# A change to a kernel

A Trainium2 kernel in raw Bass. Each change is traced through the code before it is run; then its result is given, and at the end why.

## The inputs

From the reference program:

~~~python
D_MODEL = 1024
BATCH = 1
SEQ = 1024
DEPTH = 1
MIX_WIDTH = D_MODEL
RWKV_WIDTH = MIX_WIDTH // 2
RWKV_HEAD_DIM = 64
RWKV_HEADS = RWKV_WIDTH // RWKV_HEAD_DIM
RWKV_DECAY_LORA = 64
RWKV_AAA_LORA = 64
RWKV_GATE_LORA = 128
RWKV_GN_EPS = 64e-5
GLA_WIDTH = MIX_WIDTH - RWKV_WIDTH
GLA_HEADS = 4
GLA_DV = GLA_WIDTH // GLA_HEADS
GLA_DK = GLA_DV // 2
GLA_KEY_WIDTH = GLA_HEADS * GLA_DK
GLA_GATE_LORA = 16
GLA_GATE_TEMP = 16.0
GLA_CHUNK = 64
CONV_WIDTH = 3
PLE_DIM = 256
D_FF = -(-8 * D_MODEL // (3 * 256)) * 256
NORM_EPS = 1e-6
RWKV_SPLITS = (RWKV_WIDTH, 2 * RWKV_WIDTH, 3 * RWKV_WIDTH,
               3 * RWKV_WIDTH + 2 * RWKV_DECAY_LORA,
               3 * RWKV_WIDTH + 2 * RWKV_DECAY_LORA + RWKV_AAA_LORA)
RWKV_IN_WIDTH = RWKV_SPLITS[-1] + RWKV_GATE_LORA
GLA_SPLITS = (2 * GLA_KEY_WIDTH + GLA_WIDTH, 2 * GLA_KEY_WIDTH + 2 * GLA_WIDTH)
GLA_IN_WIDTH = GLA_SPLITS[-1] + 2 * GLA_GATE_LORA
IN_WIDTH = RWKV_IN_WIDTH + GLA_IN_WIDTH
GRID_W = 64
def setup_inputs(seed=0):
    out = dict(first_inputs(seed))
    for name, value in second_inputs(seed + 1).items():
        if name != "x":
            out[name + "_2"] = value
    return out
def setup_inputs(seed=0):
    import zlib
    import numpy as np
    out = dict(_drawn_inputs(seed))
    spreads = {}
    factors = {'rwkv_ln_b': 5.857,
     'gla_a_up': 3.0,
     'ple_gate_b': 8.0,
     'ctx_2': 6.264,
     'c_ctx_2': 3.003,
     'b_ada_2': 3.407,
     'norm1_g_2': 8.0,
     'norm2_g_2': 22.074,
     'dw_bias_2': 36.919,
     'conv_ln_g_2': 51.803,
     'conv_ln_b_2': 47.371,
     'rpb_2': 25.1,
     'final_g_2': 21.769}
    for name, (base, spread) in spreads.items():
        noise = np.random.default_rng([zlib.crc32(name.encode()), seed]).standard_normal(out[name].shape)
        drawn = base * np.exp(spread * noise) if base else spread * noise
        out[name] = __import__('jax').numpy.asarray(drawn.astype(out[name].dtype))
    for name, factor in factors.items():
        out[name] = (out[name] * factor).astype(out[name].dtype)
    return out
~~~

## The kernel

This version passes the check below. Parts that the changes do not touch are left out, as marked.

~~~python
import math
from contextlib import ExitStack
import numpy as np
import concourse.bass as bass
from concourse import mybir
F32 = mybir.dt.float32
F32R = mybir.dt.float32r
ALU = mybir.AluOpType
ACTF = mybir.ActivationFunctionType
AX = mybir.AxisListType
PART = 128
TOK = 1024
HALF = 512
D = 1024
DC = D // PART
CH = 64
NBLK = TOK // PART
# ... lines 18 to 25 left out
DFF = 2816
DFF2 = 4096
CTX = 256
HEADS = 8
GRID = 64
# ... lines 31 to 36 stand in the diff
DECAY = -math.exp(-0.5)
def constants():
    c = {}
    f = np.float32
    c["ident"] = np.eye(PART, dtype=f)
    t = np.arange(PART)
    same = (t[:, None] // CH) == (t[None, :] // CH)
# ... lines 44 to 49 left out
        ps, pq = pos[:, None], pos[None, :]
# ... lines 51 to 83 left out
    tok = np.arange(TOK)
    ch = np.arange(64)
    p = np.where((ch < 32)[:, None], (tok // GRID)[None, :], (tok % GRID)[None, :]).astype(f)
# ... lines 87 to 91 left out
    cs = np.clip(np.arange(GRID) - WIN_C // 2, 0, GRID - WIN_C)
    inside = (np.arange(GRID)[None, :] >= cs[:, None]) & (np.arange(GRID)[None, :] < cs[:, None] + WIN_C)
# ... lines 94 to 98 left out
        self.sem, self.step, self.n, self.at = nc.alloc_semaphore(name), step, 0, {}
    def one(self, *name):
        self.n += 1
        if name:
            self.at[name] = self.n
        return self.sem, self.step
# ... lines 105 to 117 left out
    def wait_ge(self, *marks):
        for counter, n in marks:
            if counter.real and n > self.seen.get(counter, 0):
                self.seen[counter] = n
                self.e.wait_ge(counter.sem, n * counter.step)
# ... lines 123 to 130 left out
def blk(n):
    return slice(n * PART, (n + 1) * PART)
def rep(ap, n):
    return ap.unsqueeze(1).to_broadcast([ap.shape[0], n] + list(ap.shape[1:]))
# ... lines 135 to 138 left out
H01 = [slice(0, 64), slice(64, 128)]
class Columns:
    def __init__(self):
        self.rows, self.at, self.n = [], {}, 0
    def add(self, name, ap2d):
        self.at[name] = self.n
# ... lines 145 to 150 left out
class Kernel:
    def __init__(self, nc, ins, out):
# ... lines 153 to 158 left out
        self.sp = self.engine("sp", nc.sync)
        self.engines = (self.pe, self.act, self.dve, self.pool, self.sp)
        self.t_misc, self.t_h, self.t_st, self.t_in = (self.transfer(n) for n in ("t_misc", "t_h", "t_st", "t_in"))
        self.t_n, self.t_z, self.t_keep = (self.transfer(n) for n in ("t_n", "t_z", "t_keep"))
        self.t_k, self.t_r = ([self.transfer(f"{n}{k}") for k in range(8)] for n in ("t_k", "t_r"))
        self.t_b = [self.transfer(f"t_b{k}") for k in range(4)]
        self.t_lat = [self.transfer(f"t_lat{k}") for k in range(2)]
# ... lines 166 to 171 stand in the diff
        self.ps = nc.alloc_psum_tensor("ps", [PART, 8, HALF], F32)
        self.room, self.made, self.also = 0, 0, {}
        self.dram = {}
        for n, shape in (("h", (NBLK, PART, D)), ("rows", (4, D)), ("la", (NBLK, PART, 512)), ("sg", (2, NBLK + 1, PART, RW)), ("lo", (3, PART, TOK)),
                         ("nd", (2, LANES, PART, CH)), ("zd", (2, 8, 4, 2, 2, 16, 16)), ("v", (PART, 4, TOK)), ("y_gla", (PART, 4, TOK)),
                         ("rpb", (HEADS, RPB_R, GRID, PART))):
            self.dram[n] = nc.dram_tensor(f"{n}_dram", shape, F32, kind="Internal").ap()
# ... lines 179 to 182 left out
    def transfer(self, name):
        t = Count(self.nc, name, 16)
        self.counters.append(t)
        return t
    def sb(self, name, shape, dt=F32):
# ... lines 188 to 191 left out
        t = self.nc.alloc_sbuf_tensor_at(f"{name}_{self.made}", shape, dt, offset=self.base + self.room)
# ... lines 193 to 201 left out
        at = self.cols_at[name] + k
# ... lines 203 to 238 left out
        self.columns, self.cols_at, self.nt = c, c.at, -(-c.n // PART)
# ... lines 240 to 246 left out
        self.rows = sb("rows", [PART, self.nt, PART])
# ... lines 248 to 250 left out
    def plan_block1(self):
# ... lines 252 to 301 left out
        self.rp = sb("b_rp", [HEADS * RPB_R, PART])
# ... lines 303 to 307 left out
        put = self.put
# ... lines 309 to 343 left out
    def put(self, kb, name, shape, dt=F32):
        self.room = self.r0 + int(1024 * kb)
        return self.sb(name, shape, dt)
    def plan_tail(self):
        put, wide, rows = self.put, [PART, DC, TOK], [PART, NBLK, D]
        hf, row = [PART, DC, HALF], [PART, D]
        self.o_w, self.o_wh, self.ys = put(32, "o_w", [PART, DC, D]), put(140, "o_wh", [PART, DC, D], F32R), put(172, "ys_h", wide, F32R)
        self.o_wl, self.ys_l = put(32, "o_wl", [PART, DC, D], F32R), put(0, "ys_l", wide, F32R)
        self.H = put(64, "H", rows)
# ... lines 353 to 365 left out
        self.Yc, self.VVe, self.q, self.qr = put(32, "Yc", [PART, 4, TOK]), put(48, "VVe", [PART, NBLK, RW]), put(64, "q", [PART, 4, TOK]), put(80, "qr", [PART, 4, TOK])
        self.hc = [put(80, "hc_h", [PART, DC, CTX], F32R), put(88, "hc_l", [PART, DC, CTX], F32R)]
        self.cw = [[put(at + 4 * k, "cw", row, dt) for k in range(2)] for at, dt in ((96, F32), (112, F32R), (104, F32R))]
        self.kr, self.cp = put(152, "kr", [PART, 4, TOK]), put(168, "cp", [PART, 4, TOK + TAPS - 1])
        self.glu, self.vcT = put(184.5, "glu", [PART, TOK]), put(201, "vcT", [PART, CTX])
        self.vT = [self.glu, put(188.5, "vT", [PART, TOK])]
        self.kc, self.vc, self.crow, self.swap = put(192.5, "kc", [PART, 4, CTX]), put(196.5, "vc", [PART, 2, RW]), put(192.5, "crow", [PART, 2, D]), put(200.5, "swap", [PART, PART])
# ... lines 373 to 378 stand in the diff
        self.PT, self.ob = put(184, "PT", [PART, 12 * PART]), [put(28 + 2 * k, "ob", [PART, 8, CH]) for k in range(2)]
        self.o2_w, self.o2_h, self.y2_h, self.H2 = put(112, "o2_w", [PART, DC, D]), put(0, "o2_h", [PART, DC, D], F32R), put(64, "y2_h", wide, F32R), put(152, "H2", rows)
        self.o2_l, self.Ya_l, self.Yc_l = put(112, "o2_l", [PART, DC, D], F32R), put(96, "Ya_l", [PART, 4, TOK], F32R), put(32, "Yc_l", [PART, 4, TOK], F32R)
        self.g1_row, self.hs_b, self.g7 = put(144, "g1_row", row), put(148, "hs_b", row), put(200, "g7", row)
# ... lines 383 to 472 left out
    def split_load_sp(self, tag, ring, blocks, j, low=None):
        sp, w = self.sp, blocks[j]
        if j >= 2:
            sp.wait_ge((low or self.dve)[tag, "wl", j - 2])
        kc, m = w.shape[0] // PART, w.shape[1]
        sp.e.dma_start(ring[0][j % 2][:, 0:kc * m].rearrange("p (c n) -> p c n", c=kc), w.rearrange("(c p) n -> p c n", p=PART)) \
            .then_inc(*self.t_w[j % 2].one(tag, "w", j))
    def third_load_sp(self, tag, ring, blocks, j):
        sp, w = self.sp, blocks[j]
        if j >= 3:
            sp.wait_ge(self.pe[tag, j - 3])
        kc, m = w.shape[0] // PART, w.shape[1]
# ... lines 485 to 512 left out
    def split_pe(self, tag, ring, blocks, x, evac, order, ready={}, after={}, low=None):
        pe, ps, begun = self.pe, self.ps, set()
        for j, h in order:
            kc, m = blocks[j].shape[0] // PART, blocks[j].shape[1]
# ... lines 517 to 540 left out
    def rsqrt_dve(self, tag, n, sums, op0, c0, op1=None, c1=None, src=None, dst=None):
# ... lines 542 to 544 left out
        dve.c.tensor_scalar(v, self.ps[:, 4, 0:n] if src is None else src, c0, c1, op0, op1 if op1 is not None else ALU.bypass).then_inc(*dve.one(tag, "v"))
# ... lines 546 to 550 left out
        dve.c.tensor_tensor(y if dst is None else dst, y, t, ALU.mult).then_inc(*dve.one(tag, "y"))
# ... lines 552 to 571 left out
    def setup_sp(self):
        sp = self.sp
        sp.e.dma_start(self.ident[:], self.i["k_ident"]).then_inc(*self.t_misc.one("ident"))
        sp.wait_ge(self.dve["zeroed"])
        for at, k, src in self.columns.rows:
            sp.e.dma_start(self.rows[at % PART:at % PART + k, at // PART, 0:src.shape[1]], src).then_inc(*self.t_misc.one("rows"))
# ... lines 578 to 616 left out
        dve, at = self.dve, self.cols_at["norm_mix_pre"]
# ... lines 618 to 632 left out
    def gla_in_sp(self):
        sp, i, blocks = self.sp, self.i, self.gla_blocks()
# ... lines 635 to 648 left out
        sp.e.dma_start(self.rp[:, 48:48 + RPB_C], i["rpb_2"].rearrange("a h r c -> (a h r) c")).then_inc(*self.t_st.one("rp"))
        for j in range(5, 7):
            self.split_load_sp("g", self.w, blocks, j)
        sp.wait_ge(self.t_st["rp"])
        sp.e.dma_start(self.dram["rpb"].rearrange("h r q c -> (h r) q c"), rep(self.rp[:], GRID)).then_inc(*self.t_h.one("rpb"))
# ... lines 654 to 656 left out
        sp.e.dma_start(self.dram["la"].rearrange("n p c -> p n c"), self.g_la[:]).then_inc(*self.t_misc.one("la"))
# ... lines 658 to 666 left out
        after = {(j, 1): (lambda t=j - 2: decays(t)) for j in range(2, 6)}
        after[0, 1] = lambda: self.over_pe("x", NBLK, self.x_w[0][:].rearrange("p a b -> p (a b)"))
# ... lines 669 to 674 left out
    def gla_in_act(self):
        act, at, blocks = self.act, self.cols_at, self.gla_blocks()
# ... lines 677 to 685 left out
        act.e.activation(two(self.g_inv[:]), self.ps[:, 6:8, :], ACTF.Copy).then_inc(*act.one("x_inv"))
        act.wait_ge(act["cc"])
        hs = (slice(0, NBLK // 2), slice(NBLK // 2, NBLK))
        for j in range(13):
# ... lines 690 to 698 left out
            if j == 4:
                act.c.activation(self.g_qkv[:, 0:2, :], self.g_qkv[:, 0:2, :], ACTF.Copy, scale=CH ** -0.5).then_inc(*act.one())
            if j == 7:
# ... lines 702 to 704 left out
                for n, h in enumerate(hs):
                    act.c.activation(self.g_lb[:, h], self.g_lb[:, h], ACTF.Ln, bias=1.0).then_inc(*act.one("ln", n))
# ... lines 707 to 762 left out
        sp, i, la = self.sp, self.i, self.dram["la"]
# ... lines 764 to 779 left out
        at = self.gla_chunk(u)[d] * CH
# ... lines 781 to 785 left out
    def gla_sums_pe(self, g, pr):
        pe, t = self.pe, g // 2
        pe.wait_ge(self.pool["lal", t])
        for d in range(2):
# ... lines 790 to 795 left out
            pe.e.matmul(self.ps[:, d, :], self.g_lal[t % 2][rows, d, blk(pr)], self.gsum[rows, d, :], start=False, stop=True) \
                .then_inc(*pe.one("g_sum", g, pr, d))
    def gla_scan_pe(self):
        pe, act, dve, ps = self.pe, self.act, self.dve, self.ps
# ... lines 800 to 838 left out
        pe, ps, Kb, Qs = self.pe, self.ps, self.g_Kb[n % 2], self.g_Qs[n % 2]
# ... lines 840 to 862 left out
    def gla_scan_act(self):
        pe, act, dve, ps = self.pe, self.act, self.dve, self.ps
# ... lines 865 to 868 left out
        for b in range(4):
            act.wait_ge(pe["g_VT", b])
            act.e.activation(self.g_VT[:, 2 * b:2 * b + 2].rearrange("p c l v -> p (c l v)"), ps[:, b, :], ACTF.Copy).then_inc(*act.one("g_VT", b))
        act.wait_ge(pe["g_VT", NBLK - 1])
        def exps(g, pr):
            for d in range(2):
                act.wait_ge(pe["g_sum", g, pr, d])
# ... lines 876 to 878 left out
                act.e.activation(self.g_E[g % 2][:, 2 * d + pr].rearrange("p a b -> p (a b)"), ps[:, d, :], ACTF.Exp).then_inc(*act.one("g_E", g, pr, d))
        def keys(n, d):
            act.wait_ge(pe["g_sc", n, d])
            act.e.activation(self.g_KeT[n % 2][:, L[d]], ps[:, 2 + 2 * d:4 + 2 * d, 448:512], ACTF.Copy).then_inc(*act.one("g_KeT", n, d))
        for u in range(-2, NSUB):
# ... lines 884 to 896 left out
            if 0 <= u < NBLK:
                act.wait_ge(pe["g_oo", u])
                for d in range(2):
                    act.e.activation(self.gla_out_of(u, d), self.gla_made(d), ACTF.Copy).then_inc(*act.one("g_o", u))
# ... lines 901 to 909 left out
    def gla_scan_dve(self):
        pe, act, dve, ps = self.pe, self.act, self.dve, self.ps
# ... lines 912 to 917 left out
        def scores(n, d):
# ... lines 919 to 921 left out
            dve.c.tensor_tensor(SM[:], ps[:, 2 + 2 * d:4 + 2 * d, 0:GLEV * CH + 1], rep(self.gmask[:, d], 2), ALU.mult).then_inc(*dve.one("g_sm", n, d))
# ... lines 923 to 996 left out
    def rwkv_in_sp(self):
        sp, i, blocks, sg = self.sp, self.i, self.rwkv_blocks(), self.dram["sg"]
# ... lines 999 to 1001 left out
        sp.e.dma_start(self.dram["y_gla"], self.g_o[:]).then_inc(*self.t_keep.one("y_gla"))
        for dst, src in ((self.r_hsel[:], i["k_head_sel"]), (self.r_aup[:], i["rwkv_a_up"][0]), (self.eye[:], i["k_stack_eye"])):
            sp.e.dma_start(dst, src).then_inc(*self.t_misc.one())
# ... lines 1005 to 1013 left out
        for j in range(15):
# ... lines 1015 to 1017 left out
            if j == 4:
                sp.wait_ge(self.act["r_sglo"])
                sp.e.dma_start(self.dram["lo"][2], self.r_sglo[:]).then_inc(*self.t_st.one("lo"))
            store(self.RJOBS.get((j, 1)))
            if 8 <= j < 12:
                x = j - 8
                sp.wait_ge(self.dve["r_sh", 7 + x])
                sp.e.dma_start(self.dram["v"][:, x, :], self.rkv[:, x, :]).then_inc(*self.t_k[x].one("v", x))
# ... lines 1026 to 1038 left out
        pe, act, dve, ps = self.pe, self.act, self.dve, self.ps
# ... lines 1040 to 1067 left out
        blocks, after = self.rwkv_blocks(), {}
# ... lines 1069 to 1084 left out
        for r, src in enumerate((self.gain[:, 0, :], self.mod[:, 16:24, 0], self.gain[:, 2, :], self.mod[:, 40:48, 0])):
# ... lines 1086 to 1088 left out
    def rwkv_job_act(self, kind, n):
# ... lines 1090 to 1093 left out
        elif kind == "av":
            act.wait_ge(pe["av", n])
            if n == 2:
                act.wait_ge(self.t_st["lo"], dve["k", 0])
            elif n == 3:
                act.wait_ge(dve["r_read", 14], dve["r_sh", 13])
            act.e.activation(two(self.bb[:, n, :]), self.ps[:, 6:8, :], ACTF.Sigmoid, bias=self.col("rwkv_a0", n)).then_inc(*act.one("av", n))
# ... lines 1101 to 1105 left out
        elif kind == "VT":
# ... lines 1107 to 1109 left out
            act.e.activation(self.VT[:, :, n, :], self.ps[:, 6:8, :].rearrange("p b (t c) -> p (b t) c", c=CH), ACTF.Copy).then_inc(*act.one("VT", n))
    def rwkv_in_act(self):
        act, dve, blocks = self.act, self.dve, self.rwkv_blocks()
        act.wait_ge(self.pe["xr", "over"])
        act.e.activation(two(self.r_inv[:]), self.ps[:, 6:8, :], ACTF.Copy).then_inc(*act.one("xr_inv"))
# ... lines 1115 to 1170 left out
    def rwkv_in_dve(self):
# ... lines 1172 to 1179 left out
        for j in range(15):
            dst, mu, rows = self.rwkv_dst(j)
# ... lines 1182 to 1230 left out
    def rwkv_scan_sp(self):
        sp, sg, pe, dve = self.sp, self.dram["sg"], self.pe, self.dve
# ... lines 1233 to 1253 left out
        sp.wait_ge(dve["pr", NSUB - 1])
        for dst, src in ((self.r_hones[:], i["k_head_ones"]), (self.r_hsel2[:], i["k_head_sel"]), (self.r_gup[:], i["rwkv_g_up"][0]),
                         (self.r_sglo2[:], self.dram["lo"][2])):
            sp.e.dma_start(dst, src).then_inc(*self.t_misc.one("ro"))
        sp.e.dma_start(self.r_v[:], self.dram["v"]).then_inc(*self.t_keep.one("v_back"))
        self.meet(sp, "rwkv_scan", self.t_misc["ro"], self.t_keep["v_back"])
    def hb(self, d, b, at=0):
# ... lines 1261 to 1278 left out
    def right_sides_pe(self, u):
        pe, act, dve = self.pe, self.act, self.dve
        tok = [w[0] // CH for w in self.gla_where(u // 2, u % 2)]
# ... lines 1282 to 1290 left out
    def rwkv_scan_pe(self):
        pe, act, dve, ps = self.pe, self.act, self.dve, self.ps
        for u in range(-2, NSUB):
            n, m = u + 2, u + 1
            sums = u % 2 == 0 and (u + 4) // 2 < NBLK
            if u >= 0:
                tok = [w[0] // CH for w in self.gla_where(u // 2, u % 2)]
                S, XT, AR, BKT, MM, NM = self.S[u % 2], self.XT[u % 2], self.AR[u % 3], self.BKT[u % 3], self.MM[u % 3], self.NM[u % 3]
                v = lambda l, H: self.VT[H, tok[l // 4], l % 4, :]
            if n < NSUB:
                AR_n = self.AR[n % 3]
                for w, name in ((0, "gb"), (1, "gk")):
                    for d in range(2):
                        pe.wait_ge(dve["pr", n])
# ... lines 1305 to 1371 left out
    def exps_act(self, t):
        act, pe, dve, ps = self.act, self.pe, self.dve, self.ps
        L = [slice(0, 4), slice(4, 8)]
        for d in range(2):
# ... lines 1376 to 1378 left out
            if t:
                act.wait_ge(dve["pr", 2 * t - 1])
# ... lines 1381 to 1383 left out
    def rwkv_scan_act(self):
        pe, act, dve, ps = self.pe, self.act, self.dve, self.ps
        L = [slice(0, 4), slice(4, 8)]
        for u in range(-2, NSUB):
            if u >= 0:
                for d in range(2):
                    act.wait_ge(pe["rh", u, d])
                    act.e.activation(self.Rn[:, L[d]], self.hb(d, 2), ACTF.Copy, scale=-1.0).then_inc(*act.one("Rn", u, d))
                for d in range(2):
                    act.wait_ge(pe["uu", u, d])
                    act.e.activation(self.U[:, L[d]], self.hb(d, 2, 256), ACTF.Copy).then_inc(*act.one("U", u, d))
            if 0 <= u < NSUB // 2:
                for d in range(2):
                    tok = self.gla_where(u // 2, u % 2)[d][0]
                    act.wait_ge(pe["yy", u, d])
                    act.e.activation(self.B[:, 0:4, tok:tok + CH], self.hb(d, 2), ACTF.Copy).then_inc(*act.one("y", u, d))
# ... lines 1400 to 1416 left out
                pool.e.tensor_copy(self.Z16[:, :, 1], self.eye16[:]).then_inc(*pool.one("one", n))
# ... lines 1418 to 1420 left out
    def substitute_dve(self, n, first, end):
# ... lines 1422 to 1426 left out
        def both(x, second, first, rest):
            return bass.AP(tensor=x.tensor, offset=x.offset + first, ap=[x.ap[0], [second - first, 2]] + rest)
# ... lines 1429 to 1439 left out
    def rwkv_scan_dve(self):
        pe, act, dve, ps = self.pe, self.act, self.dve, self.ps
# ... lines 1442 to 1447 left out
        def both(x, y):
            return bass.AP(tensor=x.tensor, offset=x.offset, ap=[x.ap[0], [y.offset - x.offset, 2]] + list(x.ap[1:]))
        def products(n):
            t, AR, BK, F = n // 2, self.AR[n % 3], self.BK, self.F[n % 3]
            (tok, s), (tok_b, s_b) = self.gla_where(t, n % 2)
            W, W_b = slice(tok, tok + CH), slice(tok_b, tok_b + CH)
# ... lines 1454 to 1469 left out
            dve.c.tensor_copy(lanes(self.last[:]), end).then_inc(*dve.one("pr", n))
        products(0)
        for u in range(-2, NSUB):
# ... lines 1473 to 1478 left out
            if n < NSUB:
                for w, to, name in ((0, self.NM[n % 3], "nm"), (1, self.MM[n % 3], "mm")):
                    for d in range(2):
                        dve.wait_ge(pe[("gb", "gk")[w], n, d])
                        dve.e.tensor_tensor(to[:, L[d]].rearrange("p l a b -> p l (a b)"), self.fb(d, w),
                                            rep(self.gram_mask[:, d].rearrange("p a b -> p (a b)"), 4), ALU.mult).then_inc(*dve.one(name, n, d))
# ... lines 1485 to 1488 left out
            if u >= NSUB // 2:
                for d in range(2):
                    tok = self.gla_where(u // 2, u % 2)[d][0]
                    yv = self.B[:, 0:4, tok:tok + CH]
# ... lines 1493 to 1499 left out
            if 0 <= m < NSUB:
                for d in range(2):
                    dve.wait_ge(pe["p4", m, d])
                    dve.e.tensor_tensor(self.T[:, L[d]], self.hb(d, 0), rep(self.lev_mask[:, 0, d], 4), ALU.mult).then_inc(*dve.one("t4", m, d))
            if 0 <= m < NSUB:
# ... lines 1505 to 1508 left out
                for d in range(2):
                    dve.wait_ge(pe["p5", m, d])
                    dve.e.tensor_tensor(self.T[:, L[d]], self.hb(d, 0), rep(self.lev_mask[:, 1, d], 4), ALU.mult).then_inc(*dve.one("t5", m, d))
# ... lines 1512 to 1520 left out
    def rwkv_out_sp(self):
        sp = self.sp
        sp.e.dma_start(self.B[:, 4:8, :], self.dram["y_gla"]).then_inc(*self.t_in.one("y_gla_back"))
        self.chunks_sp("o", self.o_w, "w_out")
        sp.wait_ge(self.pe["ro_sums", 3])
        self.row_sp(self.n_post, self.i["norm_mix_post"], self.t_b[0], "n_post")
        sp.wait_ge(self.pe["ro_bonus", 3])
# ... lines 1528 to 1536 stand in the diff
        self.part_act(high[:, k, :], x[:, k, :], tag, "wh", k)
    def low_in_place(self, eng, low, x, high, *name):
        eng.e.tensor_tensor(low, x, high.bitcast(F32), ALU.subtract).then_inc(*eng.one(*name))
    def head_sum_pe(self, src, base, *name):
        pe = self.pe
        for h in range(2):
            mm = pe.e.matmul(self.ps[:, base + h, :], self.r_hones[:], src[:, half(h)], start=True, stop=True)
# ... lines 1544 to 1547 left out
    def rwkv_out_pe(self):
# ... lines 1549 to 1551 left out
        def sums(c):
            pe.wait_ge(act["ro_sq", c])
            self.token_sums_pe(self.r_sq[c % 2][:], self.r_hsel2[:], 16 * c, NBLK, "ro_sums", c, bank=6)
# ... lines 1555 to 1596 left out
    def rwkv_out_act(self):
# ... lines 1598 to 1606 left out
        def wide(c):
# ... lines 1608 to 1610 left out
            act.e.activation(self.r_wide[c % 2][:].rearrange("p (b h w) -> p b h w", b=NBLK, h=2),
                             self.st[:, 1, 16 * c:16 * c + 16].rearrange("p (b h) -> p b h", h=2).unsqueeze(3).to_broadcast([PART, NBLK, 2, CH]),
                             ACTF.Copy).then_inc(*act.one("ro_wide", c))
# ... lines 1614 to 1655 left out
        pe, act, dve, ps = self.pe, self.act, self.dve, self.ps
# ... lines 1657 to 1711 left out
    def row_sp(self, dst, src, counter, name):
        self.sp.e.dma_start(dst[:], src.to_broadcast([PART, D])).then_inc(*counter.one(name))
    def square_act(self, tag, t, col, x, junk):
        act, c = self.act, slice(col + t, col + t + 1)
        act.e.activation(junk, x, ACTF.Square, accum_out=self.st[:, 0, c]).then_inc(*act.one(tag, "sq", t))
        act.wait_ge(act[tag, "sq", t])
        act.e.activation(self.st[:, 1, c], self.st[:, 0, c], ACTF.Sqrt, scale=1.0 / D, bias=self.eps[:]).then_inc(*act.one(tag, "sqrt", t))
# ... lines 1719 to 1754 left out
        sp, i = self.sp, self.i
# ... lines 1756 to 1821 left out
    def mlp_sp(self, tag, f, nblk, ups, down, first, rows=lambda: None):
        sp, pe = self.sp, self.pe
# ... lines 1824 to 1843 left out
    def part_act(self, high, x, *name):
        self.act.e.activation(high, x, ACTF.Copy).then_inc(*self.act.one(*name))
# ... lines 1846 to 1848 left out
        pe, act, dve, ps = self.pe, self.act, self.dve, self.ps
# ... lines 1850 to 1908 left out
    def up_high_act(self, tag, f, g, free=()):
        act = self.act
        act.wait_ge(self.t_w[g % 2][tag, "up", g], *free)
# ... lines 1912 to 1944 left out
    def mlp_dve(self, tag, f, nblk, finish, hidden, add, early, tail=lambda t: None):
# ... lines 1946 to 2003 left out
    def ple_sp(self):
        sp, i, pe = self.sp, self.i, self.pe
# ... lines 2006 to 2015 left out
        for t in range(NBLK):
# ... lines 2017 to 2021 left out
            sp.e.dma_start(self.dram["h"][t], self.H[:, t, :]).then_inc(*self.t_h.one("h3", t))
# ... lines 2023 to 2070 left out
    def ple_act(self):
# ... lines 2072 to 2084 left out
        for t in range(NBLK):
            act.wait_ge(pe["pp", t])
            act.e.activation(two(self.e[:, t, :]), self.bank2(t), ACTF.Copy).then_inc(*act.one("e", t))
# ... lines 2088 to 2169 left out
    def ada_act(self, q):
        act, g, k = self.act, q // DC, q % DC
        act.wait_ge(self.t_a[q % 4]["aw", q])
        for who in self.ada_whos(q):
# ... lines 2174 to 2178 left out
            act.e.activation(to[:], self.aw[q % 4][:], ACTF.Copy, scale=self.cc[:, k, who:who + 1]).then_inc(*act.one("ada", q, who))
# ... lines 2180 to 2206 left out
    def ada_gain_dve(self):
        dve, at = self.dve, self.cols_at
        for k, (g, sc, who) in enumerate((("norm1_g_2", 8, 0), ("norm1_g_2", 8, 1), ("norm2_g_2", 32, 0))):
            dve.c.scalar_tensor_tensor(out=self.gain[:, k, :], in0=self.mod[:, sc:sc + DC, who], scalar=1.0, in1=self.cols[:, at[g]:at[g] + DC],
                                       op0=ALU.add, op1=ALU.mult).then_inc(*dve.one("gain", k))
    def in2_blocks(self):
# ... lines 2213 to 2218 stand in the diff
        sp.e.dma_start(self.crow[:], i["ctx_2"].rearrange("a (n p) c -> p (a n) c", p=PART)).then_inc(*self.t_in.one("ctx"))
        sp.e.dma_start(self.swap[:], i["k_swap"]).then_inc(*self.t_misc.one("swap"))
        for j in range(2, 20):
            self.split_load_sp("u", self.cw, blocks, j, self.pool if j == 2 else self.dve)
            if j == 15:
                sp.wait_ge(pe["VV", 3])
                sp.e.dma_start(self.rope[0][:], i["k_rope_cos"]).then_inc(*self.t_misc.one())
                sp.e.dma_start(self.rope[1][:], i["k_rope_sin"]).then_inc(*self.t_misc.one("rope"))
        sp.wait_ge(dve["ln_sum"])
# ... lines 2228 to 2241 stand in the diff
        pe.wait_ge(self.dve["c", "hs", 1], self.dve["hx", NBLK - 1])
        for c in range(DC):
            for n in range(2):
                tr = pe.e.transpose(self.ps[:, 4 + c // 2, (c % 2) * CTX + n * PART:(c % 2) * CTX + (n + 1) * PART], self.crow[:, n, blk(c)], self.ident[:])
        tr.then_inc(*pe.one("c_t"))
    def context_product_pe(self, j):
# ... lines 2248 to 2252 left out
        for k in range(DC):
            for m, (a, b) in enumerate(((wh, 0), (wh, 1), (wl, 0))):
                mm = pe.e.matmul(self.ps[:, 4, 0:CTX], a[:, k, :], self.hc[b][:, k, :], start=(k == 0 and m == 0), stop=(k == DC - 1 and m == 2))
# ... lines 2256 to 2266 left out
    def swap_pe(self, c, src, base, *ready):
        pe = self.pe
        pe.wait_ge(self.t_misc["swap"], *ready)
        for h in range(2):
            mm = pe.e.matmul(self.ps[:, base + h, :], self.swap[:], src[:, half(h)], start=True, stop=True)
        mm.then_inc(*pe.one("rope", c))
    def norm_mean_pe(self):
        pe = self.pe
        pe.wait_ge(self.dve["ln_sum"], self.act["kvc", 15], self.act["VV", 3])
        for h in range(2):
            mm = pe.e.matmul(self.ps[:, 4 + h, :], self.ones[:], self.qr[:, 0, half(h)], start=True, stop=True)
        mm.then_inc(*pe.one("ln_mean"))
    def norm_sums_pe(self):
        pe = self.pe
        pe.wait_ge(self.dve["ln_sq", 3])
        for t in range(NBLK):
            mm = pe.e.matmul(self.ps[:, 4, 2 * t:2 * t + 2], self.qr[:, 1, blk(t)], self.ones[:, 0:2], start=True, stop=True)
        mm.then_inc(*pe.one("ln", "sums"))
    def norm_over_pe(self):
        pe = self.pe
        pe.wait_ge(self.dve["ln", "wide"])
        for t in range(NBLK):
            tr = pe.e.transpose(self.ps[:, 4 + t // 4, (t % 4) * PART:(t % 4 + 1) * PART], self.qr[:, 2, blk(t)], self.ident[:])
        tr.then_inc(*pe.one("ln", "over"))
    def mixers2_pe(self):
        pe, ps, act, dve = self.pe, self.ps, self.act, self.dve
# ... lines 2293 to 2295 left out
        after = {(j, 0): (lambda j=j: self.context_product_pe(j)) for j in range(8, 16)}
        after[0, 0] = lambda: self.hx_turn_pe(NBLK - 2)
        after[1, 0] = lambda: self.hx_turn_pe(NBLK - 1)
        after[1, 1] = self.context_pe
        for n in range(4):
            after[9 + n, 1] = lambda n=n: self.values_turn_pe(n)
        after[13, 1] = lambda: self.swap_pe(4, self.kr[:, 0, :], 6, act["u", 12], act["VV", 3])
        after[15, 1] = lambda: self.swap_pe(5, self.kr[:, 1, :], 6, act["u", 13], dve["rope", 4])
# ... lines 2304 to 2308 left out
        both(16, (self.norm_mean_pe,), (self.swap_pe, 6, self.kr[:, 2, :], 6, act["u", 14], dve["rope", 5]))
        both(17, (self.norm_sums_pe,), (self.swap_pe, 7, self.kr[:, 3, :], 6, act["u", 15], dve["rope", 6]))
# ... lines 2311 to 2317 left out
    def mixers2_act(self):
# ... lines 2319 to 2326 left out
        for j in range(20):
# ... lines 2328 to 2338 left out
            elif j < 12:
# ... lines 2340 to 2342 left out
                act.e.activation(two(self.vT[n % 2][:]), self.bank2(j), ACTF.Copy).then_inc(*act.one("u", j))
                if n:
                    act.wait_ge(pe["VV", n - 1])
                act.e.activation(self.vcT[:], self.ps[:, 4, 0:CTX], ACTF.Copy).then_inc(*act.one("kvc", j))
                act.at["vT", n] = act.n
                self.values_out_act(n - 1)
            else:
                dst = self.q[:, j - 16, :] if j >= 16 else self.kr[:, j - 12, :]
                act.e.activation(two(dst), self.bank2(j), ACTF.Copy, scale=self.SC if j >= 16 else 1.0).then_inc(*act.one("u", j))
                if j < 16:
                    act.e.activation(self.kc[:, j - 12, :], self.ps[:, 4, 0:CTX], ACTF.Copy).then_inc(*act.one("kvc", j))
# ... lines 2354 to 2376 left out
    def values_out_act(self, n):
# ... lines 2378 to 2381 left out
        act.e.activation(self.VVe[:, :, blk(n)], self.turned(6), ACTF.Copy).then_inc(*act.one())
        act.e.activation(self.vc[:, :, blk(n)], self.ps[:, 5, 0:CTX].rearrange("p (a c) -> p a c", a=2), ACTF.Copy).then_inc(*act.one("VV", n))
    def mixers2_dve(self):
        act, pe, dve, ps = self.act, self.pe, self.dve, self.ps
# ... lines 2386 to 2395 left out
        def context():
            dve.wait_ge(pe["c_t"])
            turned = ps[:, 4:8, :].rearrange("p b (c t) -> p (b c) t", c=2)
            dve.c.tensor_tensor(turned, turned, rep_last(self.gain[:, 1, :].unsqueeze(2), CTX), ALU.mult).then_inc(*dve.one())
            dve.c.tensor_tensor(turned, turned, rep_last(self.mod[:, 0:DC, 1:2], CTX), ALU.add).then_inc(*dve.one("c_m"))
            dve.wait_ge(act["c_h"])
            self.part_dve(self.hc[1][:].rearrange("p (b c) t -> p b (c t)", b=4), ps[:, 4:8, :], self.hc[0][:].rearrange("p (b c) t -> p b (c t)", b=4), "c_l")
# ... lines 2403 to 2411 left out
        def rope(c, base):
            src, dst = (self.q[:, c, :], self.qr[:, c, :]) if c < 4 else (self.kr[:, c - 4, :], self.kr[:, c - 4, :])
            dve.wait_ge(pe["rope", c], self.t_misc["rope"])
            dve.e.tensor_tensor(ps[:, base:base + 2, :], ps[:, base:base + 2, :], two(self.rope[1][:]), ALU.mult).then_inc(*dve.one())
            dve.e.tensor_tensor(dst, src, self.rope[0][:], ALU.mult).then_inc(*dve.one())
            dve.c.tensor_tensor(two(dst), two(dst), ps[:, base:base + 2, :], ALU.add).then_inc(*dve.one("rope", c))
        mean, inv, tmp = self.qr[:, 0, :], self.qr[:, 1, :], self.qr[:, 2:4, :]
# ... lines 2419 to 2433 left out
        def norm_inverse():
            self.rsqrt_dve("ln", 2 * NBLK, [pe["ln", "sums"]], ALU.mult, 1.0 / RW, ALU.add, 1e-6, src=ps[:, 4, 0:2 * NBLK])
# ... lines 2436 to 2442 left out
        for s in range(20):
# ... lines 2444 to 2450 left out
            if s == 1:
                context()
# ... lines 2453 to 2472 left out
    K8 = WIN_R * GRID
    PAIRS = NBLK * 4
    @staticmethod
    def windows(t):
        out = []
        for r in (2 * t, 2 * t + 1):
            rs = min(max(r - WIN_R // 2, 0), ROWS - WIN_R)
            out.append((rs, WIN_R - 1 + rs - r))
# ... lines 2481 to 2506 stand in the diff
                pe.wait_ge(act["PT", g - 1, n])
            for j in range(6 * n, 6 * n + 6):
                if g and j == 4:
                    pe.wait_ge(dve["PT", g - 1])
                tr = pe.e.transpose(ps[:, 4 + j // 4, (j % 4) * PART:(j % 4 + 1) * PART], self.P[g % 2][n][:, blk(j % 6)], self.ident[:])
            tr.then_inc(*pe.one("PT", g, n))
        def values(g, n):
            t, pr = divmod(g, 4)
            rs, at = self.windows(t)[n][0], (2 * pr + n) * CH
# ... lines 2516 to 2530 stand in the diff
        for g in range(self.PAIRS):
            t, pr = divmod(g, 4)
            turn_probs(g, 0)
            turn_probs(g, 1)
            if g + 2 < self.PAIRS:
                scores(g + 2)
            if g == 0:
                pe.wait_ge(self.t_in["VV"])
            if pr == 0 and t:
# ... lines 2540 to 2546 stand in the diff
        def exps(g, n):
            u, (nctx, high, s_win, s_ctx) = 2 * (g % 4) + n, self.a_st[g // 4 % 2]
            act.wait_ge(dve["sc", g, n])
            if g >= 2:
                act.wait_ge(pe["PT", g - 2, n])
            if g >= 8:
                act.wait_ge(dve["ob", g // 4 - 2])
            P = self.P[g % 2][n]
            act.e.activation(P[:, 0:self.K8], self.sc[g % 2][n][:], ACTF.Exp, scale=-1.0, bias=high[:, u:u + 1], accum_out=s_win[:, u:u + 1]).then_inc(*act.one())
            act.e.activation(P[:, self.K8:], ps[:, 2 + g % 2, n * CTX:(n + 1) * CTX], ACTF.Exp, bias=high[:, u:u + 1], accum_out=s_ctx[:, u:u + 1]) \
                .then_inc(*act.one("exp", g, n))
        def turned(g, n):
            act.wait_ge(pe["PT", g, n])
            if g:
                act.wait_ge(pe["val", g - 1, n])
            act.e.activation(self.PT[:, 2 * n * HALF:(2 * n + 1) * HALF], ps[:, 4 + 2 * n, :], ACTF.Copy).then_inc(*act.one("PT", g, n))
        def folded(t):
# ... lines 2564 to 2570 stand in the diff
            turned(g, 0)
            turned(g, 1)
            if g % 4 == 0 and g:
                folded(g // 4 - 1)
            if g + 1 < self.PAIRS:
# ... lines 2576 to 2579 left out
    def attention_dve(self):
        pe, act, dve, ps = self.pe, self.act, self.dve, self.ps
        dve.wait_ge(self.t_misc["a_const"])
        def softmax(g):
            t, pr = divmod(g, 4)
# ... lines 2585 to 2599 stand in the diff
            if g:
                dve.wait_ge(pe["val", g - 1, 1])
            dve.e.tensor_copy(self.PT[:, HALF:2 * HALF], ps[:, 5, :]).then_inc(*dve.one("PT", g))
        def normalise(t):
            nctx, high, s_win, s_ctx = self.a_st[t % 2]
# ... lines 2605 to 2608 left out
            if t >= 2:
                dve.wait_ge(pe["fold", t - 2])
            dve.c.tensor_tensor(self.ob[t % 2][:], ps[:, 7, :].rearrange("p (u c) -> p u c", u=8), rep_last(s_win.unsqueeze(2), CH), ALU.mult) \
                .then_inc(*dve.one("ob", t))
        softmax(0)
        softmax(1)
        for g in range(self.PAIRS):
# ... lines 2616 to 2618 left out
            if g + 2 < self.PAIRS:
# ... lines 2620 to 2622 left out
    def mix2_sp(self):
        sp, i = self.sp, self.i
        self.row_sp(self.g1_row, self.dram["rows"][1:2, :], self.t_b[0], "g1_row")
        self.row_sp(self.g7, self.dram["rows"][2:3, :], self.t_b[1], "g7")
        for t in range(NBLK):
            sp.e.dma_start(self.H2[:, t, :], self.dram["h"][t]).then_inc(*self.t_r[t].one("h3", t))
    def mix2_pe(self):
        pe, act, dve, pool = self.pe, self.act, self.dve, self.pool
        for t in range(NBLK):
# ... lines 2632 to 2634 left out
            self.rows_pe("o2", t, (lambda k: self.y2_h[:, k, blk(t)], lambda k: (self.Ya_l, self.Yc_l)[k // 4][:, k % 4, blk(t)]),
                         (lambda k: self.o2_h[:, k, :], lambda k: self.o2_l[:, k, :]), lambda k: [pool["o2", "wl", k] if k % 2 else dve["o2", "wl", k]],
# ... lines 2637 to 2652 left out
    def hx2_low_dve(self, t):
        dve, bank = self.dve, self.hn_bank(t)
        dve.wait_ge(self.pe["n7", "tr", t])
        self.shift_dve(bank, 24, "n7", "sh", t)
        dve.wait_ge(self.act["n7", "h", t])
        self.part_dve(self.hx2[t // 4][1][:, :, blk(t % 4)], self.turned(bank), self.hx2[t // 4][0][:, :, blk(t % 4)], "n7", "l", t)
    def y2_high_act(self, t):
        act = self.act
        act.e.activation(self.y2_h[:, 0:4, blk(t)], self.Ya[:, :, blk(t)], ACTF.Copy).then_inc(*act.one())
        act.e.activation(self.y2_h[:, 4:8, blk(t)], self.Yc[:, :, blk(t)], ACTF.Copy).then_inc(*act.one("y2_h", t))
    def y2_low_dve(self, t):
        dve = self.dve
        dve.wait_ge(self.act["y2_h", t])
        self.low_in_place(dve, self.Ya_l[:, :, blk(t)], self.Ya[:, :, blk(t)], self.y2_h[:, 0:4, blk(t)])
        self.low_in_place(dve, self.Yc_l[:, :, blk(t)], self.Yc[:, :, blk(t)], self.y2_h[:, 4:8, blk(t)], "y2_l", t)
    def mix2_act(self):
# ... lines 2669 to 2671 left out
        for k in range(DC):
            self.chunk_high_act("o2", self.o2_h, self.o2_w, k)
        self.y2_high_act(1)
        for t in range(NBLK):
# ... lines 2676 to 2679 left out
            if t == NBLK - 1:
                self.up_high_act("m", self.f2, 0, [self.pe["o2", t]])
            act.wait_ge(self.dve["n7", "h", t])
            self.square_act("n7", t, 40, two(self.H2[:, t, :]), junk)
    def mix2_pool(self):
        pool = self.pool
        for k in range(1, DC, 2):
            pool.wait_ge(self.act["o2", "wh", k])
            self.low_in_place(pool, self.o2_l[:, k, :], self.o2_w[:, k, :], self.o2_h[:, k, :], "o2", "wl", k)
    def mix2_dve(self):
        dve, pe = self.dve, self.pe
        self.y2_low_dve(0)
        for k in range(0, DC, 2):
            dve.wait_ge(self.act["o2", "wh", k])
            self.low_in_place(dve, self.o2_l[:, k, :], self.o2_w[:, k, :], self.o2_h[:, k, :], "o2", "wl", k)
        self.y2_low_dve(1)
        dve.wait_ge(self.t_b[0]["g1_row"], self.t_b[1]["g7"])
        for t in range(NBLK):
# ... lines 2698 to 2701 left out
            dve.wait_ge(pe["o2", t])
# ... lines 2703 to 2712 left out
    def hx2_second_dve(self):
        dve = self.dve
        dve.wait_ge(self.pe["o2", NBLK - 1])
# ... lines 2716 to 2772 left out
        sp, out = self.sp, self.out.rearrange("b (n p) c -> n p (b c)", p=PART)
# ... lines 2774 to 2795 left out
~~~

## The check

Each version is built for the chip and then run in the instruction-level simulator with its race detector on. The run must end, and the outputs must be finite and agree with the reference within bounds. A version can fail by a data race, a semaphore race, a deadlock, NaN or inf, wrong values, a read of memory that it has not written, or a refusal by the build. The simulator fills memory that was never written with NaN and refuses most reads of bytes that still belong to an earlier tile.

## Change 1, to the kernel above

~~~diff
--- before.py
+++ after.py
@@ -31,6 +31,7 @@
 ROWS = TOK // GRID
 WIN_R, WIN_C = 8, 16
 RPB_R, RPB_C = 2 * WIN_R - 1, 2 * WIN_C - 1
+RPB_X = 14
 TAPS = 31
 HEAD_START = 24
 NEG = -1.0e30
@@ -166,6 +167,7 @@
         self.t_zb, self.t_nb = self.transfer("t_zb"), self.transfer("t_nb")
         self.t_x = [self.transfer(f"t_x{k}") for k in range(3)]
         self.t_a = [self.transfer(f"t_a{k}") for k in range(4)]
+        self.t_bx = [self.transfer(f"t_bx{n}") for n in range(4)]
         self.t_w = [self.transfer(f"t_w{n}") for n in range(2)]
         self.t_d = [self.transfer(f"t_d{n}") for n in range(2)]
         self.t_out = [self.transfer(f"t_out{n}") for n in range(2)]
@@ -373,6 +375,7 @@
         self.rope = put(184.5, "cos", [PART, TOK]), put(188.5, "sin", [PART, TOK])
         self.VVo, self.bias, self.Ya = put(14, "VVo", [PART, NBLK - 1, RW]), put(168, "bias", [PART, 4, RPB_R, GRID]), put(96, "Ya", [PART, 4, TOK])
         self.cmask, self.aeye = put(183, "cmask", [PART, GRID]), put(183.25, "aeye", [PART, CH])
+        self.bias_x = [put(at, "bias_x", [PART, RPB_X, GRID]) for at in (133.5, 137, 140.5, 200.5)]
         a_st = put(183.5, "a_st", [PART, 2, 4, 8])
         self.a_st = [[a_st[:, x, k, :] for k in range(4)] for x in range(2)]
         self.P, self.sc = ([[put(at + w * (2 * x + n), name, [PART, 256 * w]) for n in range(2)] for x in range(2)] for name, at, w in (("P", 0, 3), ("sc", 144, 2)))
@@ -1528,9 +1531,9 @@
         for t in range(NBLK):
             sp.e.dma_start(self.H[:, t, :], self.i["x"].rearrange("b (n p) c -> n p (b c)", p=PART)[t]).then_inc(*self.t_r[t].one("x", t))
         self.meet(sp, "rwkv_out", self.t_in["y_gla_back"])
-    def chunks_sp(self, tag, dst, name, *free):
+    def chunks_sp(self, tag, dst, name, *free, ks=range(8)):
         self.sp.wait_ge(*free)
-        for k in range(DC):
+        for k in ks:
             self.sp.e.dma_start(dst[:, k, :], self.i[name][0][blk(k), :]).then_inc(*self.t_k[k].one(tag, k))
     def chunk_high_act(self, tag, high, x, k):
         self.act.wait_ge(self.t_k[k][tag, k])
@@ -2213,6 +2216,11 @@
         w = self.i["w_in_2"][0]
         glu = [w[:, at + PART * g:at + PART * (g + 1)] for g in range(4) for at in (2048, 1536)]
         return glu + [w[:, PART * n:PART * (n + 1)] for n in (8, 9, 10, 11, 4, 5, 6, 7, 0, 1, 2, 3)]
+    def rpb_rows(self, h, rows):
+        return bass.AP(tensor=self.dram["rpb"].tensor, offset=h * RPB_R * GRID * PART + GRID - 1, ap=[[PART - 1, GRID], [GRID * PART, rows], [1, GRID]])
+    def bias_x_sp(self, pr):
+        for h in range(2):
+            self.sp.e.dma_start(self.bias_x[pr][H01[1 - h]], self.rpb_rows(2 * pr + h, RPB_X)).then_inc(*self.t_bx[pr].one("bias_x", pr))
     def mixers2_sp(self):
         sp, i, pe, act, dve = self.sp, self.i, self.pe, self.act, self.dve
         blocks = self.in2_blocks()
@@ -2228,14 +2236,13 @@
         sp.e.dma_start(self.cmask[:], i["k_col_mask"]).then_inc(*self.t_misc.one())
         sp.e.dma_start(self.aeye[:], i["k_stack_eye"]).then_inc(*self.t_misc.one("a_const"))
         for h in range(HEADS):
-            src = bass.AP(tensor=self.dram["rpb"].tensor, offset=h * RPB_R * GRID * PART + GRID - 1,
-                          ap=[[PART - 1, GRID], [GRID * PART, RPB_R], [1, GRID]])
-            H = (h % 2) * 64
-            sp.e.dma_start(self.bias[H:H + 64, h // 2, :, :], src).then_inc(*self.t_st.one("bias"))
+            sp.e.dma_start(self.bias[H01[h % 2], h // 2, :, :], self.rpb_rows(h, RPB_R)).then_inc(*self.t_st.one("bias"))
         sp.wait_ge(pe["u", 19])
+        for pr in range(3):
+            self.bias_x_sp(pr)
         sp.e.dma_start(self.VVo[0:64], self.VVe[64:128, 0:NBLK - 1, :]).then_inc(*self.t_in.one())
         sp.e.dma_start(self.VVo[64:128], self.VVe[0:64, 1:NBLK, :]).then_inc(*self.t_in.one("VV"))
-        self.chunks_sp("o2", self.o2_w, "w_out_2")
+        self.chunks_sp("o2", self.o2_w, "w_out_2", ks=range(0, 5))
         self.meet(sp, "mixers2", self.t_st["bias"])
     def context_pe(self):
         pe = self.pe
@@ -2481,26 +2488,37 @@
         return out
     def attention_sp(self):
         sp = self.sp
+        self.bias_x_sp(3)
+        sp.wait_ge(self.dve["sc", self.PAIRS - 1, 1])
+        self.chunks_sp("o2", self.o2_w, "w_out_2", ks=range(5, 8))
         self.meet(sp, "attention")
     def attention_pe(self):
         pe, act, dve, ps = self.pe, self.act, self.dve, self.ps
         def scores(g):
             t, pr = divmod(g, 4)
-            for n in range(2):
-                tok, key = (2 * t + n) * GRID, self.windows(t)[n][0] * GRID
-                if g:
-                    pe.wait_ge(dve["sc", g - 1, n])
-                for H in H01:
-                    pe.e.matmul(ps[H, n, :], self.qr[H, pr, tok:tok + GRID], self.kr[H, pr, key:key + self.K8], start=True, stop=True)
-                if n == 0 and pr == 2 and t:
-                    fold(t - 1)
+            if pr == 2 and t:
+                pe.wait_ge(dve["ob", t - 1])
+                fold(t - 1, 0, 7)
+            if g:
+                pe.wait_ge(dve["sc", g - 1, 0], dve["sc", g - 1, 1])
             if g >= 2:
                 pe.wait_ge(act["exp", g - 2, 1])
-            for n in range(2):
+            def window(n):
+                tok, key = (2 * t + n) * GRID, self.windows(t)[n][0] * GRID
+                for h, H in enumerate(H01):
+                    mm = pe.e.matmul(ps[H01[h ^ n], n, :], self.qr[H, pr, tok:tok + GRID], self.kr[H, pr, key:key + self.K8], start=True, stop=True)
+                return mm
+            def context(n):
                 tok = (2 * t + n) * GRID
-                for H in H01:
-                    mm = pe.e.matmul(ps[H, 2 + g % 2, n * CTX:(n + 1) * CTX], self.q[H, pr, tok:tok + GRID], self.kc[H, pr, :], start=True, stop=True)
-            mm.then_inc(*pe.one("sc", g))
+                for h, H in enumerate(H01):
+                    mm = pe.e.matmul(ps[H01[h ^ n], 2 + g % 2, n * CTX:(n + 1) * CTX], self.q[H, pr, tok:tok + GRID], self.kc[H, pr, :], start=True, stop=True)
+                return mm
+            window(0)
+            context(1)
+            window(1)
+            context(0).then_inc(*pe.one("sc", g))
+            if pr == 2 and t:
+                fold(t - 1, 1, 7)
         def turn_probs(g, n):
             pe.wait_ge(act["exp", g, n])
             if g:
@@ -2516,15 +2534,16 @@
             pe.wait_ge(act["PT", g, n], dve["PT", g])
             for j in range(6):
                 v = (self.VVo, self.VVe)[rs % 2 == 0][:, rs // 2 + j, blk(pr)] if j < 4 else self.vc[:, j - 4, blk(pr)]
-                for H in H01:
-                    mm = pe.e.matmul(ps[H, 7, at:at + CH], self.PT[:, blk(6 * n + j)][:, H], v[:, H], start=(j == 0), stop=(j == 5))
+                for h, H in enumerate(H01):
+                    mm = pe.e.matmul(ps[H, 7, at:at + CH], self.PT[:, blk(6 * n + j)][:, H], v[:, H01[h ^ n]], start=(j == 0), stop=(j == 5))
             mm.then_inc(*pe.one("val", g, n))
-        def fold(t):
-            pe.wait_ge(dve["ob", t])
-            for u in range(8):
-                for H in H01:
-                    mm = pe.e.matmul(ps[H, 7, u * GRID:(u + 1) * GRID], self.ob[t % 2][H, u, :], self.aeye[H], start=True, stop=True)
-            mm.then_inc(*pe.one("fold", t))
+        def fold(t, n, bank):
+            for pr in range(4):
+                u = 2 * pr + n
+                for h, H in enumerate(H01):
+                    mm = pe.e.matmul(ps[H01[h ^ n], bank, u * GRID:(u + 1) * GRID], self.ob[t % 2][H, u, :], self.aeye[H], start=True, stop=True)
+            if n:
+                mm.then_inc(*pe.one("fold", t))
         pe.wait_ge(self.t_misc["a_const"])
         scores(0)
         scores(1)
@@ -2540,7 +2559,9 @@
                 pe.wait_ge(act["Y", t - 1])
             values(g, 0)
             values(g, 1)
-        fold(NBLK - 1)
+        pe.wait_ge(dve["ob", NBLK - 1])
+        fold(NBLK - 1, 0, 7)
+        fold(NBLK - 1, 1, 6)
         self.meet(pe, "attention")
     def attention_act(self):
         pe, act, dve, ps = self.pe, self.act, self.dve, self.ps
@@ -2564,7 +2585,8 @@
             act.wait_ge(pe["fold", t])
             for n in range(2):
                 tok = (2 * t + n) * GRID
-                act.e.activation(self.Ya[:, :, tok:tok + GRID], ps[:, 7, :].rearrange("p (u n c) -> p n u c", u=4, n=2)[:, n], ACTF.Copy).then_inc(*act.one("Y", t))
+                bank = 6 if t == NBLK - 1 and n else 7
+                act.e.activation(self.Ya[:, :, tok:tok + GRID], ps[:, bank, :].rearrange("p (u n c) -> p n u c", u=4, n=2)[:, n], ACTF.Copy).then_inc(*act.one("Y", t))
         exps(0, 0)
         exps(0, 1)
         for g in range(self.PAIRS):
@@ -2585,15 +2607,18 @@
             nctx, high, s_win, s_ctx = self.a_st[t % 2]
             if t == 0:
                 dve.e.tensor_tensor(self.bias[:, pr], self.bias[:, pr], rep(self.cmask[:], RPB_R), ALU.add).then_inc(*dve.one("bias"))
+                dve.wait_ge(self.t_bx[pr]["bias_x", pr])
+                dve.e.tensor_tensor(self.bias_x[pr][:], self.bias_x[pr][:], rep(self.cmask[:], RPB_X), ALU.add).then_inc(*dve.one("bias"))
             dve.wait_ge(pe["sc", g])
             dve.e.tensor_reduce(nctx[:, 2 * pr:2 * pr + 2], ps[:, 2 + g % 2, :].rearrange("p (n c) -> p n c", n=2), AX.X, ALU.max, negate=True) \
                 .then_inc(*dve.one("ctx", g))
             dve.c
             for n in range(2):
                 u, off = 2 * pr + n, self.windows(t)[n][1]
+                bias = self.bias_x[pr] if n else self.bias[:, pr]
                 if g >= 2:
                     dve.wait_ge(act["exp", g - 2, n])
-                dve.e.tensor_tensor_reduce(out=self.sc[g % 2][n][:], in0=ps[:, n, :], in1=self.bias[:, pr, off:off + WIN_R, :].rearrange("p r c -> p (r c)"),
+                dve.e.tensor_tensor_reduce(out=self.sc[g % 2][n][:], in0=ps[:, n, :], in1=bias[:, off:off + WIN_R, :].rearrange("p r c -> p (r c)"),
                                            scale=-1.0, scalar=nctx[:, u:u + 1], op0=ALU.add, op1=ALU.min, accum_out=high[:, u:u + 1]).then_inc(*dve.one("sc", g, n))
         def turned(g):
             dve.wait_ge(pe["PT", g, 1])
~~~

### Trace

1. The hunks in order.
- `RPB_X = 14`: a row count.
- `t_bx`: four DMA counters.
- `bias_x`: four tiles `[128, 14, 64]` F32 at 133.5, 137, 140.5 and 200.5 KiB.
- `chunks_sp`: gains `ks`.
- `rpb_rows`, `bias_x_sp`: DRAM `rpb` into `bias_x`, halves swapped.
- `mixers2_sp`: the same `bias` loads through the helper, `bias_x` 0 to 2, and `o2_w` chunks 0 to 4 only.
- `attention_sp`: `bias_x` 3, a wait on `dve["sc", 31, 1]`, chunks 5 to 7.
- `scores`: waits first, order window 0, context 1, window 1, context 0, outputs at `H01[h ^ n]`, the fold split around them.
- `values`: V columns `H01[h ^ n]`.
- `fold`: takes n and a bank; the last block's n=1 goes to bank 6.
- `folded`: reads bank 6 in that case.
- `softmax`: masks `bias_x[pr]` and uses it for n=1.

2. Placement. A `bias_x` tile takes 14*64*4 = 3584 B, 3.5 KiB: 133.5-137, 137-140.5, 140.5-144, 200.5-204. `o2_w` starts at 112 with 4 KiB a chunk: chunks 0 to 4 end at 132, chunks 5 to 7 cover 132-144. `sc` starts at 144. `kc` takes 192.5-196.5 and `vc` 196.5-200.5, both live in attention and both clear. `g7` already reaches 204, so the top does not grow.

3. Do the first three loads overwrite live bytes? They follow `sp.wait_ge(pe["u", 19])`, and before the change chunks 5 to 7 wrote all of 132-144 behind that same wait. `cw` ends at 120. The wait closes it as far as the printed tiles show.

4. `bias_x[3]` covers `swap` (200.5-201) and `vcT` (201-202). PE reads both in mixers2. The load is issued in `attention_sp`, after `self.meet(sp, "mixers2", ...)`. The body of `meet` is left out; its use between phases that reuse bytes, such as PT at 184 over `cos`, makes it the join. `g7` at 200 is loaded in `mix2_sp`, after the attention meet and DVE's last use.

5. Chunks 5 to 7 overwrite `bias_x` 0 to 2. The last reader of any of these is a `tensor_tensor_reduce` with n=1; pair 2's last is g=30, pair 3's g=31. The wait is for `("sc", 31, 1)`, and the Trainium skill gives VectorE a strict FIFO, so pairs 28 to 30 are finished too. `chunk_high_act` still waits for `t_k[k][tag, k]`, one increment per chunk. Nothing reads chunks 5 to 7 in attention.

6. Counters. Each `t_bx[pr]` gets two DMAs of 16 and the mark stands at the second: the wait is for 32, the full sum. No third DMA shares it in the printed lines. Pair 3's load is SP's first act in attention, ahead of any wait on DVE, so softmax(3) cannot block it.

7. Does 14 rows suffice? For n=1, r is odd: r=1 gives rs=0, off=6, end 14; r=3 gives off=4; r=5 gives rs=1, off=3; r=13 gives rs=8, off=2; r=15 gives off=0. The largest end is exactly 14, in bounds. The source `[[127,64],[8192,14],[1,64]]` is a prefix of the 15-row pattern, and the destination slice is `[64,14,64]`.

8. In-place mask before read: `bias_x` is updated through `dve.e`. The lone `dve.c` after the context reduction stands between it and the first reader, just as for `self.bias`, whose add is also unguarded otherwise. The definition of `c` is left out; the existing bias and `nctx` dependencies need it to be DVE's wait on itself. The new add comes before that point, so it is covered by the same wait.

9. Head mapping. For n=1, head h is at partitions `H01[1-h]` in window and context. `bias_x` puts head `2*pr+h` at `H01[1-h]`: equal. The sums and maxima are per partition. In `values`, partition block h holds head h^n, and V columns `H01[h ^ n]` belong to that head. `ob` keeps the swap; `fold` reads rows H and writes `H01[h ^ n]`, returning head h to block h. Ya then has natural order. For n=0 nothing changes. The column mask depends on the query column; bias rows for both heads run over the same 64 queries, and the halves must agree already for two heads.

10. Operand legality. `lhsT` and `rhs` both use H, so they share rows; the output starts at 0 or 64. The Trainium skill takes the row tile from the operands' start and the column tile from the output's start, so tile (0,64) or (64,0) is allowed. For the score matmuls N is 512 or 256, within one bank.

11. Row tiles and banks. The Trainium skill's PSUM page says different row tiles must not write one bank and quadrant together. Window 0 always uses bank 0, straight; window 1 always bank 1, crossed: no mixing within a trip. Across trips each keeps its own mapping.

12. Contexts do mix in bank 2+g%2. context(1) h=1 uses tile (64,0) into partitions 0-63; context(0) h=0 later uses (0,0) into the same ones. Between them window(1) h=1 uses tile (64,0) again, 512 columns, so it cannot stream until context(1) h=1 has left that tile. MATMULs start in order, so context(0) starts after it. The other half is alike: context(1) h=0 on (0,64), window(1) h=0 on (0,64), then context(0) h=1 on (64,64). The question is whether context(1)'s last columns still drain; 512 columns of window(1) h=0 lie between for that half. For partitions 0-63, context(0) h=0 reuses row group 0, which window(1) h=0 holds for its 512 columns. That leaves ample distance from a 256-column context.

13. Folds in bank 7: n=0 straight, then eight score matmuls, then n=1 crossed. In one call, h=0 and h=1 have disjoint quadrants, and each half keeps its row tile over the four pr. At the end nothing would separate them, and `fold(NBLK - 1, 1, 6)` takes bank 6. Values are full-row matmuls and finish before fold, since `ob` reads them.

14. Is bank 6 free then? Its last user is the transpose for (31,1), read by ACT in `turned(31, 1)`. `values(31, 1)` waits for `act["PT", 31, 1]` before that point. ACT reads bank 6 again only after `pe["fold", 7]`, incremented by fold's final matmul, and MATMULs complete in order. The `bank` expression matches t=7, n=1.

15. Waits moved earlier: can they cycle? At PE trip g=4, `scores(6)` waits for `ob` 0, which needs val 3, issued in trip 3. DVE's normalise must stand before softmax(6), since the old code also waited on `ob` before incrementing `sc` 6; lines 2616-2618 are left out but this follows. `sc` 5 comes from scores(5) in trip 3. `exp` (4,1) was already awaited by `turn_probs(4, 1)`. At g=0 and 1 no exp wait applies. At trip 28, scores(30) waits for `ob` 6, the same pattern.

16. Reuse of PSUM: banks 0 and 1 are released by `sc` g-1; bank 2+g%2 by `exp` g-2 and, for the reduction, by DVE's order before `sc` g-1. `fold` 0 writes bank 7 after `ob` t-1. `values` of the new block wait for `act["Y", t - 1]`, which follows both folds. `ob[t % 2]` is overwritten after `fold` t-2, whose increment covers both halves.

17. Weighing. No fault was found. The riskiest access is context(0) crossing row tiles with context(1) in one bank, held apart by `window(1)`; next is chunks 5 to 7 over `bias_x`, closed by `sp.wait_ge(self.dve["sc", self.PAIRS - 1, 1])`. The forecast is that the version passes; what doubt remains lies in unprinted tile placements and in the order within PE.

Verdict before the run: it passes the check (chance of passing: 86 in 100).

### Result

The version failed with a data race.

~~~text
PsumBankConflict: PSUM bank conflict (core 0): PE WRITE(ps) and the earlier PE WRITE(ps) both use PSUM bank 2, partitions 0-31, and nothing orders them: the earlier instruction is PE instruction #13333 and engine PE is only synchronized with PE instructions through #13329. PSUM collision: two Tensor Engine matmuls from different row tiles (stationary operands at SBUF partitions 64 and 0, tiling mode 64x64) write the same PSUM bank quadrant (partitions 0-63 and 0-63) without ordering. The PE array runs different row tiles of one tiling mode concurrently; on trn2 this is NRT error 1004 (PSUM_COLLISION) at 4 or more fp32 columns per matmul and silently wrong sums at 1-2 columns.
Prior Instruction I-15543 :  PE Matmult out=[dt.float32@ps_set+1280:[[4096, 64], [1, 256]]] in=[dt.float32@kc_231_279_set+65536:[[1024, 64], [1, 256]], dt.float32@q_216_264_set+262208:[[4096, 64], [1, 64]]] start_tensor_calc=True stop_tensor_calc=True tile_size=(64, 64) tile_position=(64, 0) 
Current Instruction I-15546 :  PE Matmult out=[dt.float32@ps_set+1024:[[4096, 64], [1, 256]]] in=[dt.float32@kc_231_279_set:[[1024, 64], [1, 256]], dt.float32@q_216_264_set:[[4096, 64], [1, 64]]] start_tensor_calc=True stop_tensor_calc=True tile_size=(64, 64) tile_position=(0, 0) 
~~~

## Trying a fix

The prior matmul is `context(1)` with h=1: `tile_position=(64, 0)`, bank 2 at byte 1280, partitions 0-63. The current one is `context(0)` with h=0: tile (0, 0), byte 1024, the same partitions. PE is synchronized only through #13329, before #13333. The change's `H01[h ^ n]` crosses the row tiles; `window(1)` between them is queue order, which does not order different row tiles. `context(1)` needs its own increment, awaited directly before `context(0)`, so the layout and issue order stay. The same slip stands in bank 7: `fold(t - 1, 0, 7)` is straight, `fold(t - 1, 1, 7)` crossed, and the printed waits between them count no fold matmul. The n=0 fold can increment too, and the n=1 fold wait for it. Each window bank keeps one mapping.

~~~diff
--- before.py
+++ after.py
@@ -2515,6 +2515,7 @@
                 return mm
             window(0)
-            context(1)
+            context(1).then_inc(*pe.one("cross", g))
             window(1)
+            pe.wait_ge(pe["cross", g])
             context(0).then_inc(*pe.one("sc", g))
             if pr == 2 and t:
@@ -2539,10 +2540,11 @@
             mm.then_inc(*pe.one("val", g, n))
         def fold(t, n, bank):
+            if n:
+                pe.wait_ge(pe["fold_0", t])
             for pr in range(4):
                 u = 2 * pr + n
                 for h, H in enumerate(H01):
                     mm = pe.e.matmul(ps[H01[h ^ n], bank, u * GRID:(u + 1) * GRID], self.ob[t % 2][H, u, :], self.aeye[H], start=True, stop=True)
-            if n:
-                mm.then_inc(*pe.one("fold", t))
+            mm.then_inc(*pe.one("fold" if n else "fold_0", t))
         pe.wait_ge(self.t_misc["a_const"])
         scores(0)
~~~

Each wait names an increment on the last matmul of the earlier group, issued before the wait, so it orders both halves and cannot form a cycle. The 32 context marks and 8 fold marks raise the PE count by 40; existing marks are looked up by name and move with it. The fold in bank 6 waits, harmlessly. A fault in unprinted placements or a race hidden by this first error is what remains; a pass is likely. Chance of passing: 87 in 100.

The patched version passed the check.

The patched version passed; it was not run on a chip. The wait on `pe["cross", g]`, one in each call of `scores`, cures the reported fault. The offsets 1280 and 1024 in the message count fp32 elements, not bytes: bank 2 begins at element 1024 of the partition, and `context(1)` writes from 256 elements further on. The bank 7 pair was never reported, and no run tested its wait alone. Given up is the overlap of `context(0)` with the end of `context(1)`; the crossed layout stays. `fold(NBLK - 1, 1, 6)` gains a wait it does not need; `pe.wait_ge(pe["fold_0", t - 1])` before `fold(t - 1, 1, 7)` would spare it.

## Why change 1 failed

The deciding rule is in the message and on the Trainium skill's PSUM page: different row tiles may not write one bank and quadrant at the same time, and software must order them. The old code wrote `ps[H, ...]`, so each half of a bank kept one row tile. A wait on `context(1)`'s own increment supplies the order, in bank 7 as well.

Harm on a chip is unclear (not run). The skill pages keep matmul starts and ends in order, and the code puts `window(1)` between the two, but that is queue order and not a wait, and the PSUM page leaves the ordering of different row tiles to software.

The trace in hindsight. Step 12 found the exact pair, then closed it with "That leaves ample distance from a 256-column context." It took intervening work on the PE for synchronization, although step 11 had just cited the rule.

Step 12 also says that `window(1)` with h=0 holds row group 0 for 512 columns. That matmul is on tile (0, 64), while `context(0)` with h=0 is on (0, 0), a different column tile that can run beside it. The delay claimed for partitions 0-63 does not follow.

Step 13 made the same error on bank 7: it let the eight score matmuls between `fold(t - 1, 0, 7)` and `fold(t - 1, 1, 7)` stand as order. No message reported that pair; by the same rule it is likely a second fault, and in the patched version the wait on `pe["cross", g]` stands between the two folds there. Step 17's claim that no fault was found falls with these.

To carry over. When a change swaps output halves so that matmuls from different row tiles of one tiling mode write the same PSUM bank and quadrant, look for a completion wait or an explicit drain between them, even for disjoint columns. Matmuls to other banks in between and in-order issue do not count as that wait for the checker.
